# A change to a kernel

A Trainium2 kernel in Tile. Each change is traced through the code before it is run; then its result is given, and at the end why.

## The inputs

From the reference program:

~~~python
D_MODEL = 1024
BATCH = 1
SEQ = 256
DEPTH = 1
PLE_DIM = 256
N_DIFF_HEADS = 8
DIFF_HEAD_DIM = 64
DIFF_V_DIM = 2 * DIFF_HEAD_DIM
N_RET_HEADS = 4
RET_KEY_DIM = 128
RET_VAL_DIM = 2 * RET_KEY_DIM
D_FF = 4 * D_MODEL
Q_BLOCK = 128
RET_CHUNK = 128
EPS = 1e-6
DIFF_QK_W = N_DIFF_HEADS * 2 * DIFF_HEAD_DIM
DIFF_V_W = N_DIFF_HEADS * DIFF_V_DIM
RET_QK_W = N_RET_HEADS * RET_KEY_DIM
RET_V_W = N_RET_HEADS * RET_VAL_DIM
IN_SPLITS = (DIFF_QK_W, DIFF_QK_W, DIFF_V_W,
             RET_QK_W, RET_QK_W, RET_V_W, RET_V_W,
             D_MODEL, D_MODEL)
D_IN = sum(IN_SPLITS)
D_MIX = D_MODEL
MLA_HEADS = 8
MLA_NOPE = 64
MLA_ROPE = 32
MLA_V = 64
MLA_Q_RANK = 384
MLA_KV_RANK = 256
ROPE_BASE = 10000.0
MOBA_HEADS = 8
MOBA_HEAD_DIM = 64
MOBA_BLOCK = 256
MOBA_TOPK = 3
D_FF_2 = 2816
FFN_RES = 0.5
NEG_INF = -1e30
IN_SPLITS_2 = (MLA_Q_RANK, MLA_KV_RANK, MLA_ROPE,
             MOBA_HEADS * MOBA_HEAD_DIM, MOBA_HEADS * MOBA_HEAD_DIM, MOBA_HEADS * MOBA_HEAD_DIM)
def setup_inputs(seed=0):
    out = dict(first_inputs(seed))
    for name, value in second_inputs(seed + 1).items():
        if name != "x":
            out[name + "_2"] = value
    return out
def setup_inputs(seed=0):
    import zlib
    import numpy as np
    out = dict(_drawn_inputs(seed))
    spreads = {}
    factors = {'g_mix': 2.747,
     'lam_k1': 4.012,
     'lam_q2': 4.191,
     'g_diff_sub': 6.138,
     'g_ret_sub': 8.0,
     'g_mlp': 3.106,
     'g_ple': 200.0,
     'ffn1_norm_2': 6.52,
     'mix_norm_2': 6.453,
     'mla_q_norm_2': 8.0,
     'mla_kv_norm_2': 8.0,
     'ffn2_norm_2': 7.572,
     'final_norm_2': 20.45}
    for name, (base, spread) in spreads.items():
        noise = np.random.default_rng([zlib.crc32(name.encode()), seed]).standard_normal(out[name].shape)
        drawn = base * np.exp(spread * noise) if base else spread * noise
        out[name] = __import__('jax').numpy.asarray(drawn.astype(out[name].dtype))
    for name, factor in factors.items():
        out[name] = (out[name] * factor).astype(out[name].dtype)
    return out
~~~

## The kernel

This version passes the check below. Parts that the changes do not touch are left out, as marked.

~~~python
import math
from collections import deque
from contextlib import ExitStack
import numpy as np
import concourse.bacc as bacc
import concourse.bass as bass
import concourse.tile as tile
from concourse import mybir
from concourse.bass_utils import run_bass_kernel_spmd
F32 = mybir.dt.float32
F32R = mybir.dt.float32r
I32 = mybir.dt.int32
AF = mybir.ActivationFunctionType
OP = mybir.AluOpType
AX = mybir.AxisListType
S = 256
D = 1024
EPS = 1e-6
BIG = 1e32
LAM_INIT = 0.8 - 0.6 * math.exp(0.0)
SLOPES = [2.0 ** -(h + 1) for h in range(8)]
MLA_SCALE = 96.0 ** -0.5
RET_SCALE = 128.0 ** -0.5
N_RAW = 3
N_HL = 5
N_R = 12
CH1 = 2
N_WARM = 6
N_L = 3
N_P = 2
N_F = 11
class Pair:
    def __init__(self, hi, lo):
        self.hi, self.lo = hi, lo
class Banks:
    def __init__(self, ps, name):
        self.tiles = [ps.tile([128, 512], F32, name=f"{name}_{b}") for b in range(2)]
    def __getitem__(self, key):
        return self.tiles[key[1]][(key[0],) + key[2:]]
class Net:
    def __init__(self, nc, tc, ctx, I, out):
        self.nc, self.tc, self.I, self.out = nc, tc, I, out
        self.sb = ctx.enter_context(tc.tile_pool(name="sb", bufs=1))
        self.tmp = ctx.enter_context(tc.tile_pool(name="tmp", bufs=2))
        self.ps = ctx.enter_context(tc.tile_pool(name="ps", bufs=1, space=bass.MemoryType.PSUM))
        ctx.enter_context(tc.manual_schedule())
        self.raw = [self.sb.tile([128, 2048], F32, name=f"raw{i}") for i in range(N_RAW)]
        self.wh = [self.sb.tile([128, 1024], F32R, name=f"wh{i}") for i in range(N_HL)]
        self.wl = [self.sb.tile([128, 1024], F32R, name=f"wl{i}") for i in range(N_HL)]
        self.rfree = deque(self.sb.tile([128, 1024], F32R, name=f"r{i}") for i in range(N_R))
        self.ffree = deque(self.sb.tile([128, 1024], F32, name=f"f{i}") for i in range(N_F))
        self.G = [Banks(self.ps, f"g{i}") for i in range(2)]
        self.B01 = self.ps.tile([128, 2, 512], F32, name="b01")
        self.B2 = self.ps.tile([128, 512], F32, name="b2")
        self.B3 = self.ps.tile([128, 512], F32, name="b3")
# ... lines 56 to 63 left out
        self.Lfree = deque(self.sb.tile([128, 2, 384], F32, name=f"L{i}") for i in range(N_L))
        self.pfree = deque(self.sb.tile([128, 2, 384], F32, name=f"pT{i}") for i in range(N_P))
    def R(self):
        self.minr = min(getattr(self, "minr", 99), len(self.rfree) - 1)
        return self.rfree.popleft()
    def Fs(self):
        self.minf = min(getattr(self, "minf", 99), len(self.ffree) - 1)
        return self.ffree.popleft()
    def freeR(self, *ts):
        self.rfree.extend(ts)
    def freeF(self, *ts):
        self.ffree.extend(ts)
    def small(self, n, dt=F32):
        self.nsmall += 1
        return self.sb.tile([128, n], dt, name=f"sm{self.nsmall}")
    def few(self, n, dt=F32):
        return self.tmp.tile([128, 8], dt, name="few", tag="few", bufs=96)[:, :n]
    def pair(self, n):
        hs = [self.R() for _ in range((n + 3) // 4)]
        ls = [self.R() for _ in range((n + 3) // 4)]
        p = Pair([hs[t // 4][:, t % 4 * 256:t % 4 * 256 + 256] for t in range(n)],
                 [ls[t // 4][:, t % 4 * 256:t % 4 * 256 + 256] for t in range(n)])
        p.slots = hs + ls
        p.hs, p.ls = hs, ls
        return p
    def mm(self, out, a, b, start, stop):
        self.nc.tensor.matmul(out, a, b, start=start, stop=stop, skip_group_check=True)
    def mm3(self, out, ah, al, bh, bl, start, stop):
        self.mm(out, ah, bh, start, False)
        self.mm(out, ah, bl, False, False)
        self.mm(out, al, bh, False, stop)
    def tr(self, out, a, n=128):
        self.nc.tensor.transpose(out, a, self.ident[:n, :n])
    def act(self, out, a, f=AF.Copy, **k):
        self.nc.scalar.activation(out, a, f, **k)
    def tt(self, out, a, b, op):
        self.nc.vector.tensor_tensor(out, a, b, op=op)
    def ts(self, out, a, s1, s2, op0, op1=None):
        if op1 is None:
            self.nc.vector.tensor_scalar(out, a, s1, None, op0=op0)
        else:
            self.nc.vector.tensor_scalar(out, a, s1, s2, op0=op0, op1=op1)
    def stt(self, out, a, s, b, op0, op1):
        self.nc.vector.scalar_tensor_tensor(out, a, s, b, op0=op0, op1=op1)
    def sub_hi(self, lo, z, hi):
        self.tt(lo, z, hi.bitcast(F32), OP.subtract)
# ... lines 110 to 133 left out
    def piece(self, parts, units):
        p = len(self.pieces)
        self.pieces.append(parts)
        for i, (off, size, u) in enumerate(units):
            u["piece"], u["off"], u["size"] = p, off, size
            u["last"] = i == len(units) - 1
            self.units.append(u)
    def dma_piece(self, p, part=None):
        if p >= len(self.pieces):
            return
        raw = self.raw[p % N_RAW]
        for src, off, a, pitch, c0, n in self.pieces[p]:
            dst = raw[:, off:off + a * pitch].rearrange("p (a b) -> p a b", b=pitch)[:, :, c0:c0 + n]
            k = slice(0, a) if part is None else slice(part * (a // 2), (part + 1) * (a // 2))
            self.nc.sync.dma_start(dst[:, k, :], src[:, k, :])
    def wsrc(self, j):
        u = self.units[j]
        n = u["size"]
        return (self.raw[u["piece"] % N_RAW][:, u["off"]:u["off"] + n],
                self.wh[j % N_HL][:, :n], self.wl[j % N_HL][:, :n])
    def split_hi(self, upto):
        while self.nhi <= min(upto, len(self.units) - 1):
            src, hi, _ = self.wsrc(self.nhi)
            self.act(hi, src)
            self.nhi += 1
    def split_lo(self, upto):
        while self.nlo <= min(upto, len(self.units) - 1):
            src, hi, lo = self.wsrc(self.nlo)
            self.sub_hi(lo, src, hi)
            u = self.units[self.nlo]
            if u["last"]:
                self.dma_piece(u["piece"] + N_RAW)
            self.nlo += 1
    @staticmethod
    def wap(w, r0, nk, c0, n):
        return w[r0:r0 + 128 * nk, c0:c0 + n].rearrange("(k p) n -> p k n", p=128)
    def unit(self, pe, pre=None, post=None):
        return {"pe": pe, "pre": pre, "post": post}
# ... lines 172 to 188 left out
    def launch(self, gen, gap=1, when=None):
        self.queue.append((gen, gap, when, self.at + 2))
    def step(self):
        for g in list(self.active):
            try:
                next(g)
            except StopIteration:
                self.active.remove(g)
        self.wait -= 1
        while self.queue and self.wait <= 0:
            gen, gap, when, at = self.queue[0]
            if self.at < at or (when and not when()):
                break
            self.queue.popleft()
            self.wait = gap
            next(gen)
            self.active.append(gen)
    def now(self, gen):
        self.active.append(gen)
    def want(self, *banks):
        while self.held & set(banks):
            yield
    def get(self, free):
        while not free:
            yield
        return free.popleft()
    def drain(self, cond):
        n = 0
        while not cond():
            self.at += 1
            self.step()
            n += 1
            assert n < 200, "tasks do not end"
        self.drained = getattr(self, "drained", 0) + n
    def ws_pe(self, outs, act, kts, first, last, n=512):
        def pe(hi, lo):
            js, ts = range(len(kts)), range(n // 128)
            for j, t in ([(j, t) for t in ts for j in js] if last else [(j, t) for j in js for t in ts]):
                c = slice(j * n + t * 128, j * n + t * 128 + 128)
                a, kt = act(), kts[j]
                self.mm3(outs()[t], hi[:, c], lo[:, c], a.hi[kt], a.lo[kt],
                         first and j == 0 and t % 2 == 0, last and j == len(kts) - 1)
        return pe
    def as_pe(self, outs, act, kts, n, first, last, blocks=(0, 1)):
        def pe(hi, lo):
            a = act()
            for j, kt in enumerate(kts):
                for b in blocks:
                    t = slice(b * 128, b * 128 + 128)
                    c = slice(j * n, j * n + n)
                    o = outs()[b]
                    self.mm(o, a.hi[kt][:, t], hi[:, c], first and j == 0, False)
                    self.mm(o, a.hi[kt][:, t], lo[:, c], False, False)
                    self.mm(o, a.lo[kt][:, t], hi[:, c], False, last and j == len(kts) - 1)
        return pe
    def gemm(self, w, act, c0, kind, post, kts=range(8), r0=0, pre=None, n=512, scaled=False, per=None, halves=False):
        kts = list(kts)
        st = {}
        def begin():
            if pre:
                pre()
            st["g"] = self.G[self.ng % 2]
            self.ng += 1
        def outs():
            g = st["g"]
            if kind == "ws":
                return [g[:, t // 2, t % 2 * 256:t % 2 * 256 + 256] for t in range(4)]
            return [g[:, b, :n] for b in range(2)]
        def end():
            post(st["g"])
        end.scaled = scaled
        if halves:
            for h in range(2):
                def outs2(h=h):
                    return [st["g"][:, h, t * 256:t * 256 + 256] for t in range(2)]
                def end2(h=h):
                    post(st["g"], h)
                end2.scaled = scaled
                us = []
                for i in range(2):
                    f = self.ws_pe(outs2, act, kts[4 * i:4 * i + 4], i == 0, i == 1, 256)
                    us.append((1024 * i, 1024, self.unit(f, begin if h == i == 0 else None, end2 if i else None)))
                self.piece([(self.wap(w, r0 + 128 * kts[0], 8, c0 + 256 * h, 256), 0, 8, 256, 0, 256)], us)
            return
        per = per or (2 if n > 256 else 4)
        units = []
        for i in range(0, len(kts), per):
            ks = kts[i:i + per]
            first, last = i == 0, i + per >= len(kts)
            f = (self.ws_pe(outs, act, ks, first, last) if kind == "ws"
                 else self.as_pe(outs, act, ks, n, first, last))
            units.append((ks, self.unit(f, begin if first else None, end if last else None)))
        for i in range(0, len(units), 2):
            two = units[i:i + 2]
            ks = [k for u in two for k in u[0]]
            us, off = [], 0
            for kk, u in two:
                us.append((off, len(kk) * n, u))
                off += len(kk) * n
            self.piece([(self.wap(w, r0 + 128 * ks[0], len(ks), c0, n), 0, len(ks), n, 0, n)], us)
    def prologue(self):
        nc, sb, I = self.nc, self.sb, self.I
        x = I["x"]
        xt = [self.Fs(), self.Fs()]
        def load_x(h):
            for b in range(2):
                c = slice(h * 512, h * 512 + 512)
                nc.sync.dma_start(xt[b][:, c], x[0, b * 128:b * 128 + 128, c])
# ... lines 297 to 300 left out
        rows0 = sb.tile([8, 128], F32, name="rows0")
        rows = sb.tile([62, 128], F32, name="rows")
        def load_gain(name, n, dst):
            nc.sync.dma_start(dst, bass.AP(tensor=I[name].tensor, offset=I[name].offset, ap=[[128, n], [1, 128]]))
# ... lines 305 to 320 left out
        self.ones = sb.tile([128, 128], F32, name="ones")
        nc.gpsimd.memset(self.ones, 1.0)
        self.ident = sb.tile([128, 128], F32, name="ident")
# ... lines 324 to 326 left out
        self.g = sb.tile([128, 70], F32, name="gains")
        self.rb = sb.tile([128, 256], F32, name="rb")
        self.rb1 = sb.tile([128, 256], F32, name="rb1")
        self.diag = sb.tile([128, 2, 128], F32, name="diag")
        self.acc = [sb.tile([128, 256], F32, name=f"acc{i}") for i in range(2)]
# ... lines 332 to 336 left out
        def warm(n):
            for _ in range(n):
                self.mm(self.G[0][:, 0, 0:128], self.ones, self.ones, True, True)
        def transposes(ts):
            for t in ts:
                for b in range(2):
                    self.tr(banks[t][:, b * 128:b * 128 + 128], xt[b][:, t * 128:t * 128 + 128])
# ... lines 344 to 386 left out
    def gc(self, name):
        r0 = self.gcol[name][0]
        return lambda t: self.g[:, r0 + t:r0 + t + 1]
    def rest_of_prologue(self):
        nc, sb, I = self.nc, self.sb, self.I
        s1, s2 = self.Fs(), self.Fs()
        self.dm = sb.tile([128, 384], F32, name="dm")
# ... lines 394 to 402 left out
        self.pt = sb.tile([128, 2, 256], F32, name="p_tok")
# ... lines 404 to 409 left out
        for c in (slice(0, 128), slice(256, 384)):
            nc.gpsimd.affine_select(dt[:, c], dt[:, c], pattern=[[1, 128]], compare_op=OP.is_ge, fill=BIG,
                                    base=0, channel_multiplier=-1)
        yield
# ... lines 414 to 416 left out
        self.tt(lp, lv[:, 0::2, :], lv[:, 1::2, :], OP.mult)
        nc.vector.tensor_reduce(ls, lp, axis=AX.X, op=OP.add)
        le = self.few(2)
        self.act(le, ls, AF.Exp)
        self.lam = self.small(1)
        self.stt(self.lam, le[:, 0:1], LAM_INIT, le[:, 1:2], OP.add, OP.subtract)
        self.gd = self.small(1)
        self.ts(self.gd, self.gc("g_diff_sub")(0), 1.0 - LAM_INIT, None, OP.mult)
        self.gg, self.gf2 = self.small(8), self.small(8)
        a, b = self.gcol["g_final"][0], self.gcol["ffn1_norm_2"][0]
        self.tt(self.gg, self.g[:, a:a + 8], self.g[:, b:b + 8], OP.mult)
        self.tt(self.gf2, self.g[:, a:a + 8], self.g[:, a:a + 8], OP.mult)
        yield
        self.decay = sb.tile([128, 4, 384], F32, name="decay")
        for h in range(4):
            self.act(self.decay[:, h, :], dt, AF.Exp, scale=math.log(1.0 - 2.0 ** (-5.0 - h)))
            yield
        self.freeF(s1, s2)
    def positions(self):
        nc, sb = self.nc, self.sb
        f = self.Fs()
        posr, pk, neg = f.bitcast(I32)[:, 0:256], f[:, 256:512], f[:, 512:896]
        posc, pq = self.few(2, I32), self.small(2)
        P = self.I["positions_2"]
# ... lines 441 to 444 left out
        yield
        nc.vector.tensor_copy(pq, posc)
        nc.vector.tensor_copy(pk, posr)
        self.dm2, self.mask = self.decay[:, 0, :], self.decay[:, 1, :]
        for c, k, b in ((slice(0, 128), slice(0, 128), 0), (slice(128, 384), slice(0, 256), 1)):
            self.ts(neg[:, c], pk[:, k], pq[:, b:b + 1], None, OP.subtract)
        self.stt(self.dm2, neg, -1.0, neg, OP.mult, OP.max)
        self.causal(self.dm2, BIG)
        nc.gpsimd.memset(self.mask, 0.0)
        self.causal(self.mask, -BIG)
        yield
        inv = self.small(16)
        for i in range(16):
            nc.gpsimd.memset(inv[:, i:i + 1], float(np.float32(10000.0) ** np.float32(-i * 2.0 / 32.0)))
        ang, k, sh = (f[:, i:i + 32].rearrange("p (a b) -> p a b", b=16) for i in (0, 32, 64))
        for b in range(2):
# ... lines 461 to 466 left out
        for c in (c1, c2, c3):
            self.stt(ang, k, -c, ang, OP.mult, OP.add)
        pi = 3.1415925
        self.ts(ang, ang, pi, -pi, OP.min, OP.max)
        self.CC = sb.tile([128, 2, 32], F32, name="rope_cos")
        self.SS = sb.tile([128, 2, 32], F32, name="rope_sin")
# ... lines 473 to 477 left out
        for h in range(2):
            self.ts(self.CC[:, :, h * 16:h * 16 + 16], sh, -2.0, 1.0, OP.mult, OP.add)
        self.freeF(f)
    def causal(self, t, fill):
        for c in (slice(0, 128), slice(256, 384)):
            self.nc.gpsimd.affine_select(t[:, c], t[:, c], pattern=[[-1, 128]], compare_op=OP.is_ge, fill=fill,
                                         base=0, channel_multiplier=1)
    def make_diag(self, r=None):
        r = self.r if r is None else r
        for b in range(2):
            self.ts(self.diag[:, b, :], self.ident, r[:, b:b + 1], None, OP.mult)
    def bcast(self, rb):
        self.mm(self.B3[:, 256:512], self.ones, self.diag.rearrange("p a b -> p (a b)"), True, True)
        self.act(rb, self.B3[:, 256:512])
    def mean_sq(self, a, o):
        for b in range(2):
            self.mm(o[:, b:b + 1], a[:, b * 128:b * 128 + 128], self.mean_col, True, True)
    def squares(self, ts, weighted=False):
        sq, n = self.Fs(), len(ts)
        c = ts[0] % 4 * 256
        self.act(sq[:, 0:n * 256], self.xT[ts[0] // 4][:, c:c + n * 256], AF.Square)
        yield
        a = self.acc[0]
        if ts[0] == 0:
            self.nc.vector.tensor_reduce(a, sq.rearrange("p (k t) -> p t k", k=4), axis=AX.X, op=OP.add)
        else:
            for i in range(n):
                self.tt(a, a, sq[:, i * 256:i * 256 + 256], OP.add)
        if weighted:
            yield
            for i, t in enumerate(ts):
                a = self.acc[1]
                c = sq[:, i * 256:i * 256 + 256]
                if t == 0:
                    self.ts(a, c, self.gf2[:, t:t + 1], None, OP.mult)
                else:
                    self.stt(a, c, self.gf2[:, t:t + 1], a, OP.mult, OP.add)
        self.freeF(sq)
    def chain(self, ts, weighted=False):
        yield from self.squares(ts, weighted)
        if ts[-1] < 7:
            return
        for _ in range(CH1):
            yield
        yield from self.want("B3")
        o, ms = self.B3[:, 0:4], self.few(2)
        for i in range(2 if weighted else 1):
            self.mean_sq(self.acc[i], o[:, 2 * i:2 * i + 2])
        self.ts(ms, o[:, 0:2], EPS, None, OP.add)
        if weighted:
            r1, m2 = self.rsqrt(ms, 2, self.r1), self.few(2)
            self.tt(m2, r1, r1, OP.mult)
            self.tt(m2, m2, o[:, 2:4], OP.mult)
            self.ts(m2, m2, EPS, None, OP.add)
            self.tt(self.r, self.rsqrt(m2, 2), r1, OP.mult)
        else:
            self.rsqrt(ms, 2, self.r)
        self.make_diag()
        yield
        yield
        yield from self.want("B3")
        self.bcast(self.rb)
        self.xstat = True
        if weighted:
            self.make_diag(r1)
            yield
            yield
            yield from self.want("B3")
            self.bcast(self.rb1)
            gf = self.gc("g_final")
            for t in range(8):
                xo = self.xtile(t)
                if t % 2 == 0:
                    yield
                self.stt(xo, xo, gf(t), self.rb1, OP.mult, OP.mult)
            self.x1_done = True
    def xtile(self, t):
        return self.xT[t // 4][:, t % 4 * 256:t % 4 * 256 + 256]
    def new_x(self, ts, add, g):
        if ts[0] == 0:
            self.nx = self.pair(8)
        for i, t in enumerate(ts):
            add(t)
            self.act(self.nx.hi[t], self.xtile(t), scale=g(t))
            if i:
                self.lo_x(t - 1, g)
        self.lo_x(ts[-1], g)
        if ts[-1] == 7:
            self.drop_x()
            self.xn = self.nx
            self.xstat = False
    @staticmethod
    def group_tiles(c, h=None):
        return range(4 * c, 4 * c + 4) if h is None else range(4 * c + 2 * h, 4 * c + 2 * h + 2)
    def drop_x(self):
        if self.xn.slots:
            self.freeR(*self.xn.slots)
            self.xn.slots = []
    def lo_x(self, t, g):
        self.stt(self.nx.lo[t], self.xtile(t), g(t), self.nx.hi[t].bitcast(F32), OP.mult, OP.subtract)
    def rb2(self, rb=None):
        rb = self.rb if rb is None else rb
        return rb[:, None, :].to_broadcast([128, 2, 256])
    @staticmethod
    def v2(ap):
        return ap.rearrange("p (a b) -> p a b", b=256)
    def split2(self, zs, hi, lo):
        for _ in self.split2_later(zs, hi, lo):
            pass
    def split2_later(self, zs, hi, lo):
        cs = [slice(0, 512), slice(512, 1024)]
        for z, c in zip(zs, cs):
            self.act(hi[:, c], z)
        yield
        for z, c in zip(zs, cs):
            self.sub_hi(lo[:, c], z, hi[:, c])
    def ev_rows(self, g, scale=None):
        f = self.Fs()
        for b in range(2):
            z = self.v2(f[:, b * 512:b * 512 + 512])
            if scale is None:
                self.tt(z, self.v2(g[:, b]), self.rb2(), OP.mult)
            else:
                self.stt(z, self.v2(g[:, b]), scale, self.rb2(), OP.mult, OP.mult)
        return f
    def ev_tok(self, g, f=AF.Copy):
        s = self.Fs()
        for b in range(2):
            self.act(s[:, b * 512:b * 512 + 512], g[:, b], f, scale=self.r[:, b:b + 1])
        return s
    def block1_mix(self):
        w = self.I["w_in"][0]
        X = lambda: self.xn
        self.qa, self.ka, self.va = {}, {}, {}
        def qk(dst, key, c0, scale=None):
            def post(g):
                dst[key] = self.ev_rows(g, scale)
            self.gemm(w, X, c0, "ws", post, scaled=True)
        def vv(dst, key, c0, after=None):
            def post(g):
                dst[key] = self.ev_tok(g)
                if after:
                    after()
            self.gemm(w, X, c0, "as", post, scaled=True)
# ... lines 622 to 632 left out
        def heads(i):
            def go():
                self.dY[i] = self.Fs()
                if i == 0:
                    self.ya, self.yr = self.pair(8), self.pair(8)
                for l in range(4):
                    self.launch(self.diff_head(i, l), 3)
                self.launch(self.diff_norm(i), 1, lambda: self.dn[i] == 4)
            return go
# ... lines 642 to 647 left out
        def rets():
            for c in range(2):
                self.rY[c] = self.Fs()
            for h in range(4):
                self.launch(self.ret_head(h), 2)
            self.launch(self.ret_norm(), 1, lambda: self.rn == 4 and len(self.rg) == 2)
        vv(self.ret, "v1", 4608, rets)
        def gr(c):
            def post(g):
                self.rg[c] = self.ev_tok(g, AF.Silu)
            self.gemm(w, X, 5120 + 512 * c, "as", post)
# ... lines 659 to 662 left out
        vv(self.va, 1, 2560, heads(1))
        def gate(key, c0, drop=False):
            def sigmoid(f):
                self.act(f, f, AF.Sigmoid)
                yield
            def post(g):
                self.gate[key] = self.ev_rows(g)
                self.now(sigmoid(self.gate[key]))
                if drop:
                    self.drop_x()
            self.gemm(w, X, c0, "ws", post)
# ... lines 674 to 678 left out
        def post_r(c):
            def post(g):
                f = self.gate["r", c]
                for b in range(2):
                    s = slice(b * 512, b * 512 + 512)
                    self.tt(f[:, s], f[:, s], g[:, b], OP.mult)
            return post
        def post_a(c):
            def post(g):
                f, a = self.gate["r", c], self.gate["a", c]
                hi, lo = self.mix.hs[c], self.mix.ls[c]
                for b in range(2):
                    s = slice(b * 512, b * 512 + 512)
                    self.tt(a[:, s], a[:, s], g[:, b], OP.mult)
                    self.tt(a[:, s], a[:, s], f[:, s], OP.add)
                self.split2([a[:, 0:512], a[:, 512:1024]], hi, lo)
                self.freeF(f, a)
                if c == 1:
                    self.freeR(*self.ya.slots, *self.yr.slots)
            return post
        def need(cond):
            return lambda: self.drain(cond)
        for c in range(2):
            self.gemm(self.I["w_branch_ret"][0], yr, 512 * c, "ws", post_r(c), pre=need(lambda: self.rfin))
        def need_a():
            self.drain(lambda: self.dfin[0] and self.dfin[1])
            if not hasattr(self, "mix"):
                self.mix = self.pair(8)
        for c in range(2):
            self.gemm(self.I["w_branch_diff"][0], ya, 512 * c, "ws", post_a(c), pre=need_a)
        def post_o(c):
            def post(g, h=None):
                def add(t):
                    i = t % 4
                    self.tt(self.xtile(t), self.xtile(t), g[:, i // 2, i % 2 * 256:i % 2 * 256 + 256], OP.add)
                ts = self.group_tiles(c, h)
                self.new_x(ts, add, self.gc("g_mlp"))
                if ts[-1] == 7:
                    self.freeR(*self.mix.slots)
                self.now(self.chain(ts))
            return post
        for c in range(2):
            self.gemm(self.I["w_out"][0], lambda: self.mix, 512 * c, "ws", post_o(c), halves=c == 1)
    def scores(self, q, k):
        for e in range(2):
            self.mm(self.B01[:, e, 0:128], q[e][:, 0:128], k[e][:, 0:128], True, True)
        for e in range(2):
            self.mm(self.B01[:, e, 128:384], q[e][:, 128:256], k[e], True, True)
# ... lines 727 to 739 left out
    def probsT(self, ps, src, dst):
        for i in range(3):
            self.tr(ps[:, i * 128:i * 128 + 128], src[:, i * 128:i * 128 + 128])
        self.act(dst, ps[:, 0:384])
    def values(self, o, n, pT, v):
        for qb, ks in ((0, (0,)), (1, (0, 1))):
            for kb in ks:
                t = slice(qb * 128, qb * 128 + 128) if kb == 0 else slice(256, 384)
                self.mm(o[:, qb * n:qb * n + n], pT[:, t], v(kb), kb == 0, kb == qb)
    def diff_head(self, i, l):
# ... lines 750 to 752 left out
        L = yield from self.get(self.Lfree)
        yield from self.want("B01")
        self.scores([self.qa[i][r, c] for r in rows], [self.ka[i][r, c] for r in rows])
        def logits(L):
            self.stt(L, self.dm[:, None, :].to_broadcast([128, 2, 384]), -SLOPES[h], self.B01[:, :, 0:384],
                     OP.mult, OP.add)
# ... lines 759 to 775 left out
        Y = self.dY[i][:, c]
        self.act(Y, o)
        junk = self.tmp.tile([128, 256], F32, name="jk", tag="jk", bufs=1)
# ... lines 779 to 782 left out
    def split_rows(self, o, g, hi, lo):
        for a, gc, h in zip(o, g, hi):
            self.act(h, a, scale=gc)
        yield
        for a, gc, h, l in zip(o, g, hi, lo):
            self.stt(l, a, gc, h.bitcast(F32), OP.mult, OP.subtract)
    def diff_norm(self, i):
# ... lines 790 to 794 left out
        Y = self.dY[i]
# ... lines 796 to 815 left out
    def ret_head(self, h):
# ... lines 817 to 831 left out
        Y = self.rY[h // 2][:, h % 2 * 512:h % 2 * 512 + 512]
        self.act(Y, o)
        junk = self.tmp.tile([128, 256], F32, name="jk", tag="jk", bufs=1)
# ... lines 835 to 837 left out
    def ret_norm(self):
# ... lines 839 to 843 left out
        def scale(h):
            for b in range(2):
                s = self.rY[h // 2][:, h % 2 * 512 + b * 256:h % 2 * 512 + b * 256 + 256]
                g = self.rg[h // 2][:, b * 512 + h % 2 * 256:b * 512 + h % 2 * 256 + 256]
                self.stt(s, s, r[:, 2 * h + b:2 * h + b + 1], g, OP.mult, OP.mult)
# ... lines 849 to 851 left out
        for h in range(4):
# ... lines 853 to 856 left out
            Y = self.rY[h // 2][:, h % 2 * 512:h % 2 * 512 + 512]
# ... lines 858 to 867 left out
    def down_tiles(self):
        return [self.B01[:, t // 2, t % 2 * 256:t % 2 * 256 + 256] for t in range(4)] + \
               [(self.B2, self.B3)[t // 2][:, t % 2 * 256:t % 2 * 256 + 256] for t in range(4)]
    def down(self, w, i, r0, act, nk, first, last, post):
        for c in range(2):
            us = []
            if last and c == 1 and nk == 4:
                for h in range(2):
                    f = self.ws_pe(lambda h=h: self.down_tiles()[4 + 2 * h:6 + 2 * h], act, range(4), first, last, 256)
                    us.append((h * 1024, 1024, self.unit(f, None, lambda h=h: post(1, h))))
                self.piece([(self.wap(w, r0, nk, 512 + 256 * h, 256), 1024 * h, nk, 256, 0, 256) for h in range(2)], us)
                continue
            for j in range(0, nk, 2):
                f = self.ws_pe(lambda c=c: self.down_tiles()[4 * c:4 * c + 4], act, [j, j + 1],
                               first and j == 0, last and j + 2 == nk)
                p = (lambda c=c: post(c)) if j + 2 == nk else None
                us.append((j * 512, 1024, self.unit(f, None, p)))
            self.piece([(self.wap(w, r0, nk, 512 * c, 512), 0, nk, 512, 0, 512)], us)
    def split_free(self, f, hh):
        yield from self.split2_later([f[:, 0:512], f[:, 512:1024]], hh.hs[0], hh.ls[0])
        self.freeF(f)
    def relu_ffn(self):
        w1, w2 = self.I["w_ff1"][0], self.I["w_ff2"][0]
        self.h = {}
        def up(i):
            def post(g):
                hh = self.h[i] = self.pair(4)
                f = self.ev_rows(g)
                zs = [f[:, 0:512], f[:, 512:1024]]
                for z in zs:
                    self.stt(z, z, 0.0, z, OP.max, OP.mult)
                self.now(self.split_free(f, hh))
            self.gemm(w1, lambda: self.xn, 512 * i, "ws", post, scaled=True)
        def dn(i):
            def post(c, h=None):
                if c == 1 and h != 0:
                    self.freeR(*self.h[i].slots)
                if i == 7:
                    tiles = self.down_tiles()
                    ts = self.group_tiles(c, h)
                    self.new_x(ts, lambda t: self.tt(self.xtile(t), self.xtile(t), tiles[t], OP.add), self.gc("g_ple"))
                    self.now(self.chain(ts))
            self.down(w2, i, 512 * i, lambda: self.h[i], 4, i == 0, i == 7, post)
        up(0)
# ... lines 912 to 918 left out
    def also(f, g):
        def both():
            if f:
                f()
            g()
        return both
    def side_of_ffn(self):
        self.now(self.p_split())
        self.now(self.positions())
    def p_split(self):
        slot = self.R()
        self.pp = Pair([slot[:, 0:256], slot[:, 256:512]], [slot[:, 512:768], slot[:, 768:1024]])
        self.pp_slot = slot
        g = self.G[self.ng % 2]
        self.ng += 1
        for j in range(2):
            for b in range(2):
                self.tr(g[:, 0, j * 256 + b * 128:j * 256 + b * 128 + 128], self.pt[:, b, j * 128:j * 128 + 128])
        self.act(slot[:, 0:512], g[:, 0])
        yield
        self.sub_hi(slot[:, 512:1024], g[:, 0], slot[:, 0:512])
    def ple(self):
        self.pw = {}
        def post_p(c):
            def post(g):
                f = self.pw[c] = self.Fs()
                for b in range(2):
                    self.act(f[:, b * 512:b * 512 + 512], g[:, b])
                if c == 1:
                    self.freeR(self.pp_slot)
            return post
        for c in range(2):
            self.gemm(self.I["w_ple"][0], lambda: self.pp, 512 * c, "ws", post_p(c), kts=range(2))
        def post_g(c):
            def post(g, h=None):
                f = self.pw[c]
                if h != 1:
                    self.sg = self.Fs()
                sg, t = {}, self.sg
                for b in range(2) if h is None else (h,):
                    z = sg[b] = t[:, b * 512:b * 512 + 512]
                    self.tt(self.v2(z), self.v2(g[:, b]), self.rb2(), OP.mult)
                    self.act(z, z, AF.Sigmoid)
                def add(t):
                    if t % 2 == 0:
                        b = t % 4 // 2
                        self.tt(sg[b], sg[b], f[:, b * 512:b * 512 + 512], OP.mult)
                        x = self.xT[c][:, b * 512:b * 512 + 512]
                        self.tt(x, x, sg[b], OP.add)
                ts = self.group_tiles(c, h)
                self.new_x(ts, add, lambda t: self.gg[:, t:t + 1])
                if h != 0:
                    self.freeF(f, t)
                self.x1_done = False
                self.now(self.chain(ts, True))
            return post
        for c in range(2):
            self.gemm(self.I["w_ple_gate"][0], lambda: self.xn, 512 * c, "ws", post_g(c), scaled=True, halves=c == 1)
    def swiglu(self, pre, g_next, final=False):
        wg, wu, wd = (self.I[f"{pre}_w_{n}_2"][0] for n in ("gate", "up", "down"))
        self.h = {}
        sg = {}
        def silu(f, n=1024):
            self.act(f[:, 0:n], f[:, 0:n], AF.Silu)
            yield
            for c in range(0, n, 512):
                self.tt(self.v2(f[:, c:c + 512]), self.v2(f[:, c:c + 512]), self.rb2(), OP.mult)
        def gate(i):
            def post(g):
                f = sg[i] = self.ev_rows(g)
                self.now(silu(f))
            self.gemm(wg, lambda: self.xn, 512 * i, "ws", post, scaled=True)
        def up(i):
            def post(g):
                hh = self.h[i] = self.pair(4)
                f = sg[i]
                for b in range(2):
                    s = slice(b * 512, b * 512 + 512)
                    self.tt(f[:, s], f[:, s], g[:, b], OP.mult)
                self.now(self.split_free(f, hh))
            self.gemm(wu, lambda: self.xn, 512 * i, "ws", post)
        def both():
            st = {}
            def begin():
                st["g"] = self.G[self.ng % 2]
                self.ng += 1
            def outs():
                return [st["g"][:, t // 2, t % 2 * 256:t % 2 * 256 + 256] for t in range(4)]
            def post():
                self.now(later(st["g"]))
            def later(g):
                hh = self.h[5] = self.pair(2)
                f = self.Fs()
                self.tt(self.v2(f[:, 0:512]), self.v2(g[:, 0]), self.rb2(), OP.mult)
                yield
                yield from silu(f, 512)
                self.tt(f[:, 0:512], f[:, 0:512], g[:, 1], OP.mult)
                yield
                self.act(hh.hs[0][:, 0:512], f[:, 0:512])
                yield
                self.sub_hi(hh.ls[0][:, 0:512], f[:, 0:512], hh.hs[0][:, 0:512])
                self.freeF(f)
            for i in range(2):
                us = []
                for j in range(2):
                    k = 4 * i + 2 * j
                    f = self.ws_pe(outs, lambda: self.xn, [k, k + 1], k == 0, k == 6)
                    us.append((j * 1024, 1024, self.unit(f, begin if k == 0 else None, post if k == 6 else None)))
                self.piece([(self.wap(wg, 512 * i, 4, 2560, 256), 0, 4, 512, 0, 256),
                            (self.wap(wu, 512 * i, 4, 2560, 256), 0, 4, 512, 256, 256)], us)
        def dn(i):
            nk = 4 if i < 5 else 2
            if final:
                return self.down_final(wd, i, nk)
            def post(c):
                if c == 1:
                    self.freeR(*self.h[i].slots)
                if i == 5:
                    assert self.x1_done
                    tiles = self.down_tiles()
                    for ts in [range(4)] if c == 0 else [range(4, 6), range(6, 8)]:
                        self.new_x(ts, lambda t: self.stt(self.xtile(t), tiles[t], 0.5, self.xtile(t), OP.mult, OP.add),
                                   self.gc(g_next))
                        self.now(self.chain(ts))
            self.down(wd, i, 512 * i, lambda: self.h[i], nk, i == 0, i == 5, post)
        gate(0)
        up(0)
        for i in range(1, 5):
            gate(i)
            up(i)
            dn(i - 1)
        both()
        dn(4)
        dn(5)
    def down_final(self, wd, i, nk):
        def outs(c):
            return lambda: [self.B01[:, c, :], (self.B2, self.B3)[c]]
        if i < 5:
            for c in range(2):
                us = []
                for j in range(0, nk, 2):
                    f = self.as_pe(outs(c), lambda: self.h[i], [j, j + 1], 512, i == 0 and j == 0, False)
                    p = (lambda: self.freeR(*self.h[i].slots)) if c == 1 and j + 2 == nk else None
                    us.append((j * 512, 1024, self.unit(f, None, p)))
                self.piece([(self.wap(wd, 512 * i, nk, 512 * c, 512), 0, nk, 512, 0, 512)], us)
            return
        w = {}
        def keep(hi, lo):
            w[0] = (hi, lo)
        def fin(hi, lo):
            w[1] = (hi, lo)
            self.fss = self.small(4)
            self.xg = [self.Fs(), self.Fs()]
            for b in range(2):
                for c in range(2):
                    self.as_pe(outs(c), lambda: self.h[5], [0, 1], 512, False, True, (b,))(*w[c])
                    self.finish(b, c)
        us = [(0, 1024, self.unit(keep)), (1024, 1024, self.unit(fin))]
        self.piece([(self.wap(wd, 2560, 2, 512 * c, 512), 1024 * c, 2, 512, 0, 512) for c in range(2)], us)
    def finish(self, b, c):
        f, ss, xg = self.xtok[b], self.fss, self.xg[b]
        s = slice(c * 512, c * 512 + 512)
        o = self.B01[:, c, :] if b == 0 else (self.B2, self.B3)[c]
        self.stt(f[:, s], o, 0.5, f[:, s], OP.mult, OP.add)
        self.act(xg[:, s], f[:, s], AF.Square, accum_out=ss[:, 2 * b + c:2 * b + c + 1])
        if (b, c) == (1, 0):
# ... lines 1085 to 1091 left out
        for c in range(2):
            s = slice(c * 512, c * 512 + 512)
            self.act(self.xtok[0][:, s], self.xtok[0][:, s], scale=r[:, 0:1])
            self.nc.scalar.dma_start(self.out[0, 0:128, s], self.xtok[0][:, s])
            self.stt(f[:, s], f[:, s], r[:, 1:2], self.grow[:, s], OP.mult, OP.mult)
            self.nc.sync.dma_start(self.out[0, 128:256, s], f[:, s])
    def x_tokens(self):
        self.grow = self.Fs()
        gf = self.I["final_norm_2"]
        self.nc.scalar.dma_start(self.grow, bass.AP(tensor=gf.tensor, offset=gf.offset, ap=[[0, 128], [1, D]]))
        self.xtok = [self.Fs(), self.Fs()]
        n = 0
        yield
        yield
        yield
        for c in range(2):
            for b in range(2):
                p = (self.B01[:, 0], self.B01[:, 1], self.B2, self.B01[:, 0])[n]
                n += 1
                yield from self.want("B01", "B2")
                for i in range(4):
                    self.tr(p[:, i * 128:i * 128 + 128], self.xtile(4 * c + i)[:, b * 128:b * 128 + 128])
                self.act(self.xtok[b][:, c * 512:c * 512 + 512], p)
                yield
        self.freeF(*self.xT)
    def block2_mix(self):
        w = self.I["w_in_2"][0]
        X = lambda: self.xn
        self.cF = {}
        self.latent = False
        self.m = {}
        self.mla = {"n": 0}
        self.nmo = 0
        def post_c(c):
            def post(g):
                for b in range(2):
                    if c == 0:
                        self.cF[b] = self.Fs()
                    self.act(self.cF[b][:, c * 336:c * 336 + 336], g[:, b, 0:336])
                if c == 1:
                    self.now(self.latents())
            return post
        for c in range(2):
            self.gemm(w, X, 336 * c, "as", post_c(c), n=336, per=3, scaled=c == 1)
        wq, wkv = self.I["mla_w_uq_2"][0], self.I["mla_w_ukv_2"][0]
        def uq(i):
            def post(g):
                f = self.mla["qF", i] = self.Fs()
                for b in range(2):
                    self.act(f[:, b * 384:b * 384 + 384], g[:, b, 0:384], scale=self.rq[:, b:b + 1])
                self.now(self.rope(f))
            self.gemm(wq, lambda: self.cq, 384 * i, "as", post, kts=range(3), n=384,
                      pre=lambda: self.drain(lambda: self.latent))
        def ukv(i):
            def post(g):
                f = self.mla["kF", i] = self.Fs()
                if i == 0:
                    self.mla["v"] = self.Fs()
                for b in range(2):
                    kv = g[:, b].rearrange("p (h c) -> p h c", c=128)
# ... lines 1152 to 1155 left out
                    self.act(v, kv[:, :, 64:128], scale=self.rkv[:, b:b + 1])
                    self.nc.vector.tensor_copy(fk[:, :, 64:96], self.kr[:, b, None, :].to_broadcast([128, 4, 32]))
                if i == 1:
                    self.freeR(*self.cT)
# ... lines 1160 to 1162 left out
        def moba():
            for j in range(4):
                self.launch(self.attn_pair(j, "moba"), 2)
        def post_m(key, scale):
            def post(g):
                self.m[key] = self.ev_rows(g, scale)
                if key == "k":
                    moba()
            return post
        def post_mv(g):
            self.drop_x()
            self.m["v"] = self.ev_tok(g)
        self.gemm(w, X, 672, "ws", post_m("q", 0.125), scaled=True)
        for i in range(2):
            uq(i)
# ... lines 1178 to 1184 left out
        for kp in range(4):
            us = []
            for c in range(2):
                def begin(kp=kp, c=c):
                    if kp == 0:
                        st[c] = self.G[self.ng % 2]
                        self.ng += 1
                    kind = ("mla", "moba")[kp // 2]
                    self.drain(lambda: {(kind, kp % 2 * 2), (kind, kp % 2 * 2 + 1)} <= self.adone)
                def outs(c=c):
                    return [st[c][:, t // 2, t % 2 * 256:t % 2 * 256 + 256] for t in range(4)]
                def act(kp=kp):
                    return self.oT[kp // 2]
                k = kp % 2 * 2
                f = self.ws_pe(outs, act, [k, k + 1], kp == 0, kp == 3)
                p = (lambda c=c: self.post_o2(c, st[c])) if kp == 3 else None
                us.append((c * 1024, 1024, self.unit(f, begin, p)))
            self.piece([(self.wap(wo, 256 * kp, 2, 512 * c, 512), 1024 * c, 2, 512, 0, 512) for c in range(2)], us)
    def post_o2(self, c, g):
        def add(t):
            i = t % 4
            self.tt(self.xtile(t), self.xtile(t), g[:, i // 2, i % 2 * 256:i % 2 * 256 + 256], OP.add)
        for ts in [range(4)] if c == 0 else [range(4, 6), range(6, 8)]:
            self.new_x(ts, add, self.gc("ffn2_norm_2"))
            self.now(self.chain(ts))
        if c == 1:
            self.freeR(*self.oT[0].slots, *self.oT[1].slots)
            self.now(self.x_tokens())
    def latents(self):
        ss, ms = self.few(4), self.few(4)
        junk = self.Fs()
        for b in range(2):
            self.act(junk[:, 0:384], self.cF[b][:, 0:384], AF.Square, scale=self.r[:, b:b + 1], accum_out=ss[:, b:b + 1])
            self.act(junk[:, 384:640], self.cF[b][:, 384:640], AF.Square, scale=self.r[:, b:b + 1],
                     accum_out=ss[:, 2 + b:3 + b])
        yield
        cT = self.cT = [self.R() for _ in range(3)]
        his = [cT[0][:, t * 256:t * 256 + 256] for t in range(4)] + [cT[2][:, 0:256]]
        los = [cT[1][:, t * 256:t * 256 + 256] for t in range(4)] + [cT[2][:, 256:512]]
        gq, gk = self.gc("mla_q_norm_2"), self.gc("mla_kv_norm_2")
        gs = [gq(0), gq(1), gq(2), gk(0), gk(1)]
        def tiles(ts, o, bank):
            yield from self.want(bank)
            self.held.add(bank)
            for t, p in zip(ts, o):
                for b in range(2):
                    self.tr(p[:, b * 128:b * 128 + 128], self.cF[b][:, t * 128:t * 128 + 128])
            yield from self.split_rows(o, [gs[t] for t in ts], [his[t] for t in ts], [los[t] for t in ts])
            self.held.remove(bank)
# ... lines 1234 to 1242 left out
        yield from tiles((4,), [self.B01[:, 0, 0:256]], "B01")
        self.latent = True
        yield
        kr = self.kr = self.sb.tile([128, 2, 32], F32, name="kr")
# ... lines 1247 to 1252 left out
        self.tt(kr, t1, t2, OP.add)
        self.freeF(junk, *self.cF.values())
    def rope(self, f):
        t = self.tmp.tile([128, 4, 32], F32, name="rt", tag="rt")
        for b in range(2):
            v = f[:, b * 384:b * 384 + 384].rearrange("p (h c) -> p h c", c=96)
            x, x1, x2 = v[:, :, 64:96], v[:, :, 64:80], v[:, :, 80:96]
            C = self.CC[:, b, None, :].to_broadcast([128, 4, 32])
            s1 = self.SS[:, b, None, 0:16].to_broadcast([128, 4, 16])
            s2 = self.SS[:, b, None, 16:32].to_broadcast([128, 4, 16])
            self.tt(t[:, :, 0:16], x2, s1, OP.mult)
            self.tt(t[:, :, 16:32], x1, s2, OP.mult)
# ... lines 1265 to 1267 left out
    def attn_pair(self, j, kind):
        if kind == "mla":
            qf, kf = self.mla["qF", j // 2], self.mla["kF", j // 2]
            T = self.Fs()
            yield from self.want("B2", "B3")
            for e in range(2):
                p = (self.B2, self.B3)[e]
                for i, f in enumerate((qf, kf)):
                    for b in range(2):
                        c = b * 384 + (j % 2 * 2 + e) * 96
# ... lines 1278 to 1280 left out
            if j % 2:
                self.freeF(qf, kf)
            q, k = ([T[0:96, e * 512 + i:e * 512 + i + 256] for e in range(2)] for i in (0, 256))
            v, key = self.mla["v"], 0
            def logits(L):
                self.stt(L, self.B01[:, :, 0:384], MLA_SCALE, self.mask[:, None, :].to_broadcast([128, 2, 384]),
                         OP.mult, OP.add)
        else:
# ... lines 1289 to 1292 left out
            def logits(L):
                for e in range(2):
                    self.stt(L[:, e], self.dm2, -SLOPES[2 * j + e], self.B01[:, e, 0:384], OP.mult, OP.add)
        L = yield from self.get(self.Lfree)
        yield from self.want("B01")
# ... lines 1298 to 1344 left out
    def build(self):
        self.oT = {}
        self.block1_mix()
        self.relu_ffn()
        self.ple()
        self.swiglu("ffn1", "mix_norm_2")
        self.block2_mix()
        self.swiglu("ffn2", None, final=True)
        self.prologue()
        self.run_units()
NAMES = [
# ... lines 1356 to 1360 left out
def build(nc, tc, I, out):
    with ExitStack() as ctx:
        Net(nc, tc, ctx, I, out).build()
def kernel(**inputs):
    nc = bacc.Bacc("TRN2", target_bir_lowering=False, num_devices=1)
    arrays, aps = {}, {}
    for name in NAMES:
        a = np.ascontiguousarray(inputs[name])
        arrays[f"in_{name}"] = a
        aps[name] = nc.dram_tensor(f"in_{name}", a.shape, mybir.dt.from_np(a.dtype), kind="ExternalInput").ap()
    out = nc.dram_tensor("out", (1, S, D), F32, kind="ExternalOutput").ap()
    with tile.TileContext(nc) as tc:
        build(nc, tc, aps, out)
    r = run_bass_kernel_spmd(nc, [arrays], core_ids=[0])
    return r.results[0]["out"]
~~~

## The check

Each version is built for the chip and then run in the instruction-level simulator with its race detector on. The run must end, and the outputs must be finite and agree with the reference within bounds. A version can fail by a data race, a semaphore race, a deadlock, NaN or inf, wrong values, a read of memory that it has not written, or a refusal by the build. The simulator fills memory that was never written with NaN and refuses most reads of bytes that still belong to an earlier tile. Tile gives a tile its slot at its first write; tiles of one tag take their slots in the order in which the code first writes them, while other ready work may be reordered; a deadlock over slots is found when the kernel is built.

## Change 1, to the kernel above

~~~diff
--- before.py
+++ after.py
@@ -24,7 +24,9 @@
 N_RAW = 3
 N_HL = 5
 N_R = 12
-CH1 = 2
+L_PLE = 2
+L_MIX = 4
+L_FFN = 3
 N_WARM = 6
 N_L = 3
 N_P = 2
@@ -499,7 +501,7 @@
         yield
         a = self.acc[0]
         if ts[0] == 0:
-            self.nc.vector.tensor_reduce(a, sq.rearrange("p (k t) -> p t k", k=4), axis=AX.X, op=OP.add)
+            self.add_up(a, [sq[:, i * 256:i * 256 + 256] for i in range(4)])
         else:
             for i in range(n):
                 self.tt(a, a, sq[:, i * 256:i * 256 + 256], OP.add)
@@ -509,15 +511,18 @@
                 a = self.acc[1]
                 c = sq[:, i * 256:i * 256 + 256]
                 if t == 0:
-                    self.ts(a, c, self.gf2[:, t:t + 1], None, OP.mult)
+                    self.nc.gpsimd.tensor_scalar(a, c, self.gf2[:, t:t + 1], None, op0=OP.mult)
                 else:
-                    self.stt(a, c, self.gf2[:, t:t + 1], a, OP.mult, OP.add)
+                    self.nc.gpsimd.scalar_tensor_tensor(a, c, self.gf2[:, t:t + 1], a, op0=OP.mult, op1=OP.add)
         self.freeF(sq)
-    def chain(self, ts, weighted=False):
+    def add_up(self, a, cs):
+        for i, c in enumerate(cs[1:]):
+            self.nc.gpsimd.tensor_tensor(a, a if i else cs[0], c, op=OP.add)
+    def chain(self, ts, weighted=False, late=2):
         yield from self.squares(ts, weighted)
         if ts[-1] < 7:
             return
-        for _ in range(CH1):
+        for _ in range(late):
             yield
         yield from self.want("B3")
         o, ms = self.B3[:, 0:4], self.few(2)
@@ -970,7 +975,7 @@
                 if h != 0:
                     self.freeF(f, t)
                 self.x1_done = False
-                self.now(self.chain(ts, True))
+                self.now(self.chain(ts, True, L_PLE))
             return post
         for c in range(2):
             self.gemm(self.I["w_ple_gate"][0], lambda: self.xn, 512 * c, "ws", post_g(c), scaled=True, halves=c == 1)
@@ -1039,7 +1044,7 @@
                     for ts in [range(4)] if c == 0 else [range(4, 6), range(6, 8)]:
                         self.new_x(ts, lambda t: self.stt(self.xtile(t), tiles[t], 0.5, self.xtile(t), OP.mult, OP.add),
                                    self.gc(g_next))
-                        self.now(self.chain(ts))
+                        self.now(self.chain(ts, late=L_MIX))
             self.down(wd, i, 512 * i, lambda: self.h[i], nk, i == 0, i == 5, post)
         gate(0)
         up(0)
@@ -1206,7 +1211,7 @@
             self.tt(self.xtile(t), self.xtile(t), g[:, i // 2, i % 2 * 256:i % 2 * 256 + 256], OP.add)
         for ts in [range(4)] if c == 0 else [range(4, 6), range(6, 8)]:
             self.new_x(ts, add, self.gc("ffn2_norm_2"))
-            self.now(self.chain(ts))
+            self.now(self.chain(ts, late=L_FFN))
         if c == 1:
             self.freeR(*self.oT[0].slots, *self.oT[1].slots)
             self.now(self.x_tokens())
~~~

### Trace

1. The hunks, in order.
 - Hunk 1 replaces `CH1 = 2` with `L_PLE = 2`, `L_MIX = 4` and `L_FFN = 3`. No buffer is touched.
 - Hunk 2: in `squares`, the VectorE `tensor_reduce` into `acc[0]` becomes `self.add_up(a, [...4 slices of sq...])`.
 - Hunk 3: the weighted sum in `acc[1]` moves from VectorE to GpSimd, with `gf2[:, t:t+1]` as the pointer scalar. `add_up` is added, and `chain` gets `late=2` in place of `CH1`.
 - Hunk 4: `post_g` of `ple` passes `L_PLE`.
 - Hunk 5: `swiglu`'s last `post` passes `late=L_MIX`.
 - Hunk 6: `post_o2` passes `late=L_FFN`.
 - No PSUM bank, tag, pool or shape changes.

2. Hunk 1: is `CH1` still read anywhere? Its printed read was `for _ in range(CH1):`, now `range(late)`. No other printed line reads it. Parts of `prologue`, `block1_mix` and others are left out, so an unseen read is not guessed at. The three new names are module globals, defined before any call.

3. Hunk 2: run `add_up` with `cs` = sq[0:256], [256:512], [512:768], [768:1024].
 - The loop runs over `cs[1:]`, three trips.
 - Trip i=0: `a if i else cs[0]` gives cs[0], so a = cs[0] + cs[1]. The stale `acc[0]` is not read.
 - Trip i=1: a = a + cs[2].
 - Trip i=2: a = a + cs[3].
 - All four tiles are counted once. The removed reduce viewed sq as (k=4, t=256) and summed over k, which is the same sum. Only fp32 rounding order can differ.

4. Is all of sq written when `ts[0] == 0`? In the printed callers that case is `group_tiles(0)` or `range(4)`, so n = 4 and `self.act(sq[:, 0:n * 256], ...)` fills columns 0 to 1023. `halves` is set only for c == 1, which gives ranges (4,6) and (6,8) and takes the `else` branch. The removed reduce also read all 1024 columns, so the set of bytes read is identical.

5. Operands on GpSimd.
 - `acc[0]` and `acc[1]` are `sb.tile([128, 256], F32)`, sq comes from `ffree` in SBUF, and `gf2` is `small(8)` in SBUF. None is PSUM, which the Trainium skill's GPSIMD page forbids to that engine.
 - The dtype is fp32 throughout, and no int32 is involved.
 - `tensor_tensor` add on GpSimd is described there.
 - For `gpsimd.tensor_scalar` with a [128,1] pointer and for `gpsimd.scalar_tensor_tensor`, the Trainium skill does not say whether the builder accepts them. The arguments match the kernel's own VectorE wrappers: `(out, a, s1, None, op0=...)` and `(out, a, s, b, op0=, op1=)`. No printed line shows a refusal, but this remains the open risk.

6. Consecutive Pool instructions: can trip i=1 read `a` stale? The skill's GPSIMD page warns that Q7 cores are not synchronised between consecutive Pool instructions when one reads partitions that another core wrote. Here core k writes partitions 16k to 16k+15 of `a` and reads those same partitions next; out and inputs all start at partition 0, with no cross-partition step. Besides, all of these are pool tiles whose RAW edges Tile records. The hazard named by the page does not arise.

7. Cross-engine edges on acc and sq.
 - `acc[0]`: Pool writes it for ts 0–3. In a later chain, `self.tt(a, a, sq[...], OP.add)` on VectorE reads and writes it, then PE reads it in `mean_sq`.
 - `acc[1]`: Pool writes t=0..3, then t=4,5, then 6,7, and PE reads it.
 - `self.freeF(sq)` returns the tile at Python level while Pool may still be reading. A later `Fs()` user writes the same tile object, and Tile orders that write after Pool's reads.
 - No raw semaphore is written, so none can be met by the wrong increment.
 - Does the order of the chains hold? The generators for ts 0–3 and ts 4–7 sit in `active` in launch order, and each does its accumulation on its second `next`, so ts 0–3 accumulates first. The amount of `late` comes after accumulation and cannot reorder it.

8. `gf2` is written by VectorE in `rest_of_prologue`: `self.tt(self.gf2, ...)`. The weighted read happens only in `ple`, after the FFN. The writer is the same as for the removed VectorE form; Pool now takes the wait through Tile.

9. Hunk 4: `chain(ts, True, L_PLE)` binds weighted=True, late=2. The count matches the old `CH1`, so `x1_done` comes at the same step.

10. Hunk 5: `late=4`. Count steps after `now`:
 - Step 1 does Square; step 2 accumulates and yields; steps 3–5 yield; step 6 does `mean_sq`, `rsqrt` and `make_diag`; step 8 does `bcast` and sets `xstat = True`. Formerly this was step 6.
 - Who reads `rb` or `r` early? `block2_mix`'s first gemm has `scaled=c == 1`. Its c=0 post only copies `g[:, b, 0:336]`, unscaled. The c=1 post launches `latents`, which reads `self.r`; its `end.scaled` is True. The next is `post_m("q", 0.125)`, also scaled.
 - The consumer of `scaled` is in `run_units`, which is left out. `new_x` sets `xstat = False` and `chain` sets it True, the printed halves of that gate.
 - Six units (336 columns, per=3 over 8 tiles, twice) precede the scaled post, so it may now wait longer at the gate. `drain` allows fewer than 200 trips.

11. B3 during that extra wait. The statistics use `B3[:, 0:4]` and `B3[:, 256:512]`. The earlier contents, `tiles[6]` and `tiles[7]`, were read by `new_x` in `add` before `now(chain)`. Later printed B3 users are attention tasks that follow scaled posts, and `want("B3")` guards holds. If a hold existed it would need `latents`, which itself follows `xstat`; no cycle forms.

12. Hunk 6: `late=3` puts `xstat` at step 7.
 - `gate(0)` in ffn2 is scaled, with four units; `ev_rows` reads `rb` after the gate.
 - The old count of 6 already passed four units, so a later `xstat` is the kind of delay this flag handles.
 - `down_final` first writes B3 in `dn(0)`, after gate(0), up(0), gate(1) and up(1). `bcast`'s start=True matmul therefore precedes that accumulation and cannot clear its bits.
 - `x_tokens` uses B01 and B2 only and calls `freeF(*self.xT)` at its end; `chain` reads xT only in step 1, before that.

13. Is an older `r` or `rb` overwritten while in use? Overwriting now happens later than before, so past readers gain time. The `later` task of `both()` finishes ahead of `dn(5)` consuming `h[5]`.

14. Weighing. The sum is unchanged, the writes are ordered by tile tracking, and the longer waits sit behind `scaled`/`xstat`. The riskiest new access is Pool's in-place read of `acc[1]` with the `gf2` pointer. It is closed for data by the t == 0 branch, which writes `a` first, and by the tile edge to `mean_sq`. What remains is acceptance of `gpsimd.scalar_tensor_tensor` by the build, and the unseen gate in `run_units`. The forecast is a pass, with a build refusal as the next likeliest outcome.

Verdict before the run: it passes the check (chance of passing: 77 in 100).

### Result

The version was refused by the build.

~~~text
ValueError: I-5019: Engine Pool is invalid for TensorScalarPtr instruction. Must be DVE. A scalar_tensor_tensor runs only on the Vector engine (DVE), and the compiler refuses the program. Use nc.vector.scalar_tensor_tensor
  line 180, in run_units: self.step()
  line 196, in step: next(g)
  line 522, in chain: yield from self.squares(ts, weighted)
  line 516, in squares: self.nc.gpsimd.scalar_tensor_tensor(a, c, self.gf2[:, t:t + 1], a, op0=OP.mult, op1=OP.add)
~~~

## Trying a fix

Step 5 left this open: line 516 in `squares`, hunk 3's `gpsimd.scalar_tensor_tensor`, is the refused TensorScalarPtr on Pool. The t == 0 `gpsimd.tensor_scalar` was called first without refusal. Multiplying in place, then adding, keeps the sum on GpSimd; no other printed line has this slip.

~~~diff
--- before.py
+++ after.py
@@ -514,5 +514,6 @@
                     self.nc.gpsimd.tensor_scalar(a, c, self.gf2[:, t:t + 1], None, op0=OP.mult)
                 else:
-                    self.nc.gpsimd.scalar_tensor_tensor(a, c, self.gf2[:, t:t + 1], a, op0=OP.mult, op1=OP.add)
+                    self.nc.gpsimd.tensor_scalar(c, c, self.gf2[:, t:t + 1], None, op0=OP.mult)
+                    self.nc.gpsimd.tensor_tensor(a, a, c, op=OP.add)
         self.freeF(sq)
     def add_up(self, a, cs):
~~~

Both replacement calls use forms that the build already reached before line 516. The product overwrites `c`, a slice of `sq`, but the sum into `acc[0]` reads that slice earlier in the code, so Tile orders the overwrite after it, and `sq` is freed afterwards. No slot is added. The remaining risks are a later check of the pointer `tensor_scalar` on Pool and the longer waits meeting the left-out gate in `run_units`. A pass is likely. Chance of passing: 85 in 100.

The patched version passed the check.

The refusal confirms step 5's open risk for `scalar_tensor_tensor`. The passing run bears out, for the build and the simulator, both GpSimd forms and the longer waits; the patched version was not run on a chip. The patch cures the fault for the check and keeps the weighted sum on GpSimd. It gives up the fused instruction, and the in-place product now waits for the `acc[0]` sum that reads the same slice of `sq`.

## Why change 1 failed

The deciding rule comes from the build: a `scalar_tensor_tensor` may be issued only on the Vector engine, whatever its operands, values and order. In the passing kernel `squares` made this sum through `self.ts` and `self.stt`, and both wrappers call `nc.vector`, so the rule was met. `gpsimd.tensor_scalar` with a pointer scalar and `gpsimd.tensor_tensor` are accepted, as the patched version shows.

On a chip. The build refuses this version, so no program exists and nothing reaches a chip.

The trace in hindsight. Step 5 met the right line and left its acceptance open, but then leaned on the arguments matching the VectorE wrappers. A matching signature says nothing about which engine may run the instruction. The printed code gave a hint, not proof: `stt` and `ts` go only to `nc.vector`, and the printed GpSimd calls of the kernel are `memset` and `affine_select`. Step 5 also put `gpsimd.tensor_scalar` under the same risk; the patched version shows that this form is accepted. Step 14 named the refusal as the next likeliest outcome yet ranked it below a pass.

Step 7 says that each chain accumulates on its second `next`; a weighted chain sums `acc[1]` on its third, after the extra `yield`, though the order of the chains still holds. Step 11 calls the later printed B3 users attention tasks, but `down_final` also writes B3 later; step 12 covers that use. Step 6 compares cores correctly, since all operands start at partition 0.

To carry over. When a change moves an instruction from VectorE to GpSimd, check for each instruction kind that the new engine may issue it at all; legal memory, dtype and argument order do not settle that, and `scalar_tensor_tensor` belongs to VectorE only.
